# A change to a kernel

A Trainium2 kernel in raw Bass. Each change is traced through the code before it is run; then its result is given, and at the end why.

## The inputs

From the reference program:

~~~python
D_MODEL = 1024
BATCH = 1
SEQ = 256
DEPTH = 2
N_MIXERS = 2
CONV_WIDTH = 3
ATTN_GROUPS = ((128, 1), (512, 4), (2048, 16))
N_GROUPS = len(ATTN_GROUPS)
HEADS_PER_GROUP = 5
HEAD_DIM = 64
ATTN_WIDTH = N_GROUPS * HEADS_PER_GROUP * HEAD_DIM
ROPE_THETA = 10000.0
D_FF = 2816
N_EXPERTS = 8
TOP_K = 2
D_FF_EXPERT = 2816
RMS_EPS = 1e-6
N_EVEN = (DEPTH + 1) // 2
N_ODD = DEPTH // 2
CTX_LEN = 256
GRID_W = 64
N_EVEN_2 = (DEPTH + 1) // 2
N_ODD_2 = DEPTH // 2
EPS = 1e-6
ML_HEADS = 4
ML_DQK = 128
ML_DV = 128
ML_CHUNK = 64
ML_QK_W = ML_HEADS * ML_DQK
ML_W = ML_HEADS * ML_DV
ML_GATES = 4 * ML_HEADS
GLA_HEADS = 4
GLA_DK = 64
GLA_DV = 128
GLA_LR = 16
GLA_TAU = 16.0
GLA_CHUNK = 32
GLA_QK_W = GLA_HEADS * GLA_DK
GLA_W = GLA_HEADS * GLA_DV
MIX_W = ML_W + GLA_W
IN_SIZES = (ML_QK_W, ML_QK_W, ML_W, ML_W, ML_GATES, GLA_QK_W, GLA_QK_W, GLA_W, GLA_W, 2 * GLA_LR)
IN_WIDTH = sum(IN_SIZES)
RW_HEAD = 64
RW_HEADS = D_MODEL // RW_HEAD
RW_DECAY_LR = 64
RW_A_LR = 64
def setup_inputs(seed=0):
    out = dict(first_inputs(seed))
    for name, value in second_inputs(seed + 1).items():
        if name != "x":
            out[name + "_2"] = value
    return out
def setup_inputs(seed=0):
    import zlib
    import numpy as np
    out = dict(_drawn_inputs(seed))
    spreads = {}
    factors = {'ffn_conv_b_2': 6.811,
     'ev_conv_b_2': 33.261,
     'ev_gla_b_2': 4.989,
     'ev_head_g_2': 64.0,
     'rw_w1_2': 8.0,
     'rw_w2_2': 8.0,
     'rw_a0_2': 4.938,
     'rw_a1_2': 5.036,
     'rw_a2_2': 4.935}
    for name, (base, spread) in spreads.items():
        noise = np.random.default_rng([zlib.crc32(name.encode()), seed]).standard_normal(out[name].shape)
        drawn = base * np.exp(spread * noise) if base else spread * noise
        out[name] = jnp.asarray(drawn.astype(out[name].dtype))
    for name, factor in factors.items():
        out[name] = (out[name] * factor).astype(out[name].dtype)
    return out
~~~

## The kernel

This version passes the check below. Parts that the changes do not touch are left out, as marked.

~~~python
import numpy as np
import concourse.bass as bass
from concourse import mybir
F32 = mybir.dt.float32
I32 = mybir.dt.int32
U32 = mybir.dt.uint32
ALU = mybir.AluOpType
ACT = mybir.ActivationFunctionType
AX = mybir.AxisListType
P = 128
D = 1024
KD = D // P
S = 256
T = 2 * S
F = 2816
KF = F // P
NE = 8
# ... lines 18 to 49 left out
        self.sem = nc.alloc_semaphore(name)
# ... lines 51 to 55 left out
        self.sem, self.base = sem, base
    def at(self, n):
        return self.base + n
class Link:
    def __init__(self, signal, eng):
        self.s, self.eng, self.n, self.turn, self.per = signal, eng, 0, None, 0
    def loop(self, turn, per):
        self.turn, self.per, self.start = turn, per, self.n
    def value(self):
        if self.turn is None:
            return self.s.base + self.n
        return self.turn * self.per + (self.s.base + self.n)
# ... lines 68 to 73 left out
    def wait(self):
        self.eng.wait_ge(self.s.sem, self.value())
    def end_loop(self, turns):
        assert self.n - self.start == self.per, f"{self.s.sem}: {self.n - self.start} a turn, not {self.per}"
        self.n = self.start + self.per * turns
        self.turn = None
    def close(self):
        self.s.base += self.n
class Kernel:
    def __init__(self, nc, aps):
# ... lines 84 to 95 left out
        self.ps = nc.alloc_psum_tensor("ps", [P, 8, 512], F32)
        c = lambda i, n=1: self.const[:, i * P:(i + n) * P]
        self.ident, self.ones, self.prot = c(0), c(1), c(2)
# ... lines 99 to 108 left out
        self.mm = sig("matmul_done")
# ... lines 110 to 123 left out
        for name in ("gate_known", "turned", "shifted", "part", "changed", "odd_changed", "summed",
# ... lines 125 to 181 left out
def refill(k, sp, unit_done, n_units, turn=None, per=0, total_units=None, ahead=None, first=0):
    for u in range(first, n_units):
        if turn is None:
# ... lines 185 to 188 left out
        else:
            sp.wait_ge(k.mm.sem, turn * per + k.mm.at(unit_done[u]))
            src = k.a["weights"][bass.ds(turn * n_units + (k.unit + u + RING), 1)].squeeze(0)
        sp.dma_start(k.ring[:, k.slot(u), :], src).then_inc(k.w_in[k.slot(u)], 16)
def gemm(k, pe, n_out, kt, rhs, out, before, signals, first=0, turn=None, rounds=0, plan=None, ada=None, ready=None):
    for i in range(first, first + n_out * kt):
# ... lines 195 to 197 left out
        if p == 0 or i == first:
            need = k.landed(at)
            pe.wait_ge(k.w_in[k.slot(at)], need if turn is None else turn * (16 * rounds) + need)
# ... lines 201 to 204 left out
        mm = pe.matmul(out(o), lhsT=k.ring[:, k.slot(at), p * P:(p + 1) * P], rhs=rhs(kk),
                       start=kk == 0, stop=kk == kt - 1)
# ... lines 207 to 211 left out
class Modulation:
    def __init__(self, k, groups, c, width, bank):
        self.k, self.groups, self.c, self.width, self.bank = k, groups, c, width, bank
        self.units = groups * KD // 4
        self.at = 7 if width == 1 else width * (groups - 1)
# ... lines 217 to 226 left out
        o, half = divmod(v, 2)
# ... lines 228 to 289 left out
class Finish:
    def __init__(self, k, ada, rows, tail):
        self.k, self.ada, self.rows, self.tail = k, ada, rows, tail
        self.copied, self.turned, self.taken = (k.shared("modulation_" + n, 1) for n in ("copied", "turned", "taken"))
        self.n = ada.width * ada.groups
    def scalar(self, act):
        act.activation(self.rows, self.k.ps[:, self.ada.bank, :], ACT.Copy).then_inc(self.copied.sem, 1)
    def tensor(self, pe):
# ... lines 298 to 304 left out
        mm.then_inc(self.turned.sem, 1)
    def vector(self, dve):
        k = self.k
        link = Link(k.dvel, dve)
        dve.wait_ge(self.turned.sem, self.turned.at(1))
# ... lines 310 to 323 left out
def finish1(k, ada, i, rows, late=None):
    def tail(dve, link, columns):
# ... lines 326 to 329 left out
        own = min(ada.groups, 6)
# ... lines 331 to 347 left out
def ada1(k, bank, groups=6):
    return Modulation(k, groups, 0, 1, bank)
def ada2(k, bank):
    return Modulation(k, 12, 8, 2, bank)
class Rms:
# ... lines 353 to 377 left out
    def to_all(self, pe):
        pe.wait_ge(self.inverse.sem, self.inverse.at(1))
        for b in self.blocks:
            mm = pe.matmul(self.k.ps[:, self.SPREAD, b * P:(b + 1) * P], lhsT=self.r[:, b:b + 1].to_broadcast([P, P]),
                           rhs=self.k.ident, start=True, stop=True)
# ... lines 383 to 431 left out
        self.before, self.Y, self.n = before, Y, cols.stop - cols.start
# ... lines 433 to 470 left out
        self.before = Rms(k, "beside", (2, 3), 400)
# ... lines 472 to 686 left out
class Seven:
# ... lines 688 to 698 left out
        self.S = [take(4 * WIDE).rearrange("p (s n) -> p s n", s=4) for _ in range(2)]
# ... lines 700 to 710 left out
    def products(self, pe, u, first_free, sums_done):
        k, S, T, B, done = self.k, self.S[u % 2], self.T, self.B, self.done
        A = self.quarter(u)
# ... lines 714 to 719 left out
        after = lambda name, u: pe.wait_ge(k.dve.sem, k.dve.at(done[name, u]))
        pe.wait_ge(k.w_in[k.slot(place)], k.landed(place))
        first_free(u)
        product(A(1, 1), B(1, 1), self.FIRST, True, False)
# ... lines 724 to 730 left out
        product(A(1, 2), B(2, 1), self.FIRST, False, True)
        after("U3", u)
        product(A(2, 2), T[4], self.SEVENTH, False, True)
# ... lines 734 to 746 left out
    def sums(self, dve, u):
        k, S, done = self.k, self.S[u % 2], self.done
        A = self.quarter(u)
# ... lines 750 to 753 left out
        dve.tensor_tensor(S[:, 0, :], A(2, 1), A(2, 2), ALU.add).then_inc(k.dve.sem, 1)
        dve.tensor_tensor(S[:, 2, :], A(1, 1), A(2, 1), ALU.subtract).then_inc(k.dve.sem, 1)
        dve.wait_ge(k.dve.sem, k.dve.at(done["S1", u]))
        dve.tensor_tensor(S[:, 1, :], S[:, 0, :], A(1, 1), ALU.subtract).then_inc(k.dve.sem, 1)
        dve.wait_ge(k.dve.sem, k.dve.at(done["S2", u]))
        dve.tensor_tensor(S[:, 3, :], A(1, 2), S[:, 1, :], ALU.subtract).then_inc(k.dve.sem, 1)
# ... lines 760 to 776 left out
def stage_swiglu(k, i, ada, pre, rms, finishes):
# ... lines 778 to 782 left out
    A = k.W[:, 0:KF * S].rearrange("p (o t) -> p o t", o=KF)
    sil = k.W[:, KF * S:(KF + 2) * S].rearrange("p (o t) -> p o t", o=2)
    down0 = 2 * KF
    done = {("A", 0): 9}
# ... lines 787 to 791 left out
    for u in range(1, KF):
        for name, v in [("U2", u), ("U3", u), ("C22", u)] + [("A", u - 1)] * (u > 1) + \
# ... lines 794 to 798 left out
    done["C21", 0] = done["C12", 0] = done["A", 0]
    done["first", 0] = 1
    done["A", KF - 1] = n + 1
    acts = done["half", KF - 1] = 3 * KF - 2
    dves = done["A", KF - 1]
    seven = Seven(k, p, k.H[:, :, LAT], S, 7680, done)
    ends = [sum(m.units for m in ada.each[:n + 1]) - 1 for n in range(3)]
    turn = {next(u for u in range(KF) if p.at(u) > p.place[1, ends[n]]): n for n in range(2)}
    with nc.Block() as block:
# ... lines 808 to 811 left out
        def _(pe):
# ... lines 813 to 819 left out
            for u in range(1, KF):
# ... lines 821 to 823 left out
                if u in turn:
                    finishes[turn[u]].tensor(pe)
# ... lines 826 to 829 left out
            gemm(k, pe, 8, KF, lambda kk: A[:, kk, :], lambda o: k.ps[:, o % 4, 0:S],
                 before_down, signals, first=down0 * KD, plan=p, ada=ada)
        @block.scalar
        def _(act):
# ... lines 834 to 840 left out
            for u in range(1, KF):
# ... lines 842 to 844 left out
                if u in turn:
                    act.wait_ge(k.mm.sem, k.mm.at(unit_done[p.place[1, ends[turn[u]]]]))
                    finishes[turn[u]].scalar(act)
                seven.product_done(act, u, seven.P2)
                if u >= 2:
                    act.wait_ge(k.dve.sem, k.dve.at(done["A", u - 2]))
# ... lines 851 to 862 left out
        def _(dve):
            def gated(u):
                dve.wait_ge(k.act.sem, k.act.at(done["half", u]))
# ... lines 866 to 872 left out
                dve.tensor_tensor(A[:, u, :], up, sil[:, u % 2, :], ALU.mult).then_inc(k.dve.sem, 1)
# ... lines 874 to 879 left out
            for u in range(1, KF):
# ... lines 881 to 886 left out
                if u in turn:
                    finishes[turn[u]].vector(dve)
# ... lines 889 to 900 left out
def stage_attention(k, pre):
    nc = k.nc
    W = k.W
# ... lines 904 to 1049 left out
    with nc.Block() as block:
# ... lines 1051 to 1083 left out
        def _(pe):
            def turn(h):
                pe.wait_ge(k.dve.sem, k.dve.at(1 + 2 * h + 2))
                if h >= 2:
                    pe.wait_ge(k.act.sem, k.act.at(1 + h - 1))
                for sb in range(2):
                    for b in range(2):
                        mm = pe.transpose(k.ps[:, h % 2, sb * S + b * P:sb * S + (b + 1) * P],
                                          Pm[:, h, b, sb * P:(sb + 1) * P], k.ident)
                mm.then_inc(k.mm.sem, 1)
# ... lines 1094 to 1102 left out
            turn(0)
            for h in range(NHEAD):
                if h + 1 < NHEAD:
                    turn(h + 1)
# ... lines 1107 to 1118 left out
class Moe:
    def __init__(self, k):
        W = k.W
        self.Ht = W[:, 0:2048].rearrange("p (b d) -> p b d", b=2)
        self.A = W[:, 2048:10496].rearrange("p (f r n) -> p f r n", f=KF, r=3)
# ... lines 1124 to 1126 left out
        self.back = W[:, 15104:15872].rearrange("p (r t) -> p r t", r=3)
        free = k.H[:, :, :].rearrange("p k t -> p (k t)")
        self.Y = free[:, 0:3 * D].rearrange("p (r d) -> p r d", r=3)
        self.G = free[:, 3 * D:3 * D + 3 * S].rearrange("p (r f) -> p r f", r=3)
# ... lines 1131 to 1138 left out
CHUNKS = F // S
# ... lines 1140 to 1142 left out
MM_TURNED = [3 * c + 6 for c in range(CHUNKS - 1)] + [3 * CHUNKS + 1]
MM_UNIT = [2, 3] + [3 * c + 1 + h for c in range(1, CHUNKS) for h in range(2)]
MM_BACK, MM_OUT = 3 * CHUNKS + 2, 3 * CHUNKS + 2 + KF // 2
MM_UNIT += [MM_BACK + u + 1 for u in range(KF // 2)]
MM_SLOT = MM_OUT + KD
DVE_A = 2 + 2 * CHUNKS
DVE_SLOT = DVE_A + KD
ACT_SLOT = 2 + CHUNKS + 3
def stage_router(k, moe, pre):
# ... lines 1152 to 1155 left out
    with nc.Block() as block:
# ... lines 1157 to 1160 left out
        def _(pe):
# ... lines 1162 to 1169 left out
            for b in range(2):
                for kk in range(KD):
                    mm = pe.transpose(k.ps[:, 4 + 2 * b + kk // 4, (kk % 4) * P:(kk % 4 + 1) * P],
                                      k.H[:, kk, S + b * P:S + (b + 1) * P], k.ident)
# ... lines 1174 to 1234 left out
def gates_and_rest(k, moe, dve):
# ... lines 1236 to 1247 left out
    over, score, down = sm[:, 24:40], sm[:, 70:78], sm[:, 40:56]
    link(dve.tensor_scalar(over[:, 0:NE], moe.tokens, float(FIRST), None, ALU.is_gt))
    link(dve.tensor_scalar(over[:, NE:2 * NE], moe.tokens, float(FIRST + P), None, ALU.is_gt))
    link(dve.tensor_scalar(down, columns[:, 0:2 * NE], -1.0, 2.0 * NE, ALU.mult, ALU.add))
    link(dve.tensor_tensor(down, down, over, ALU.mult))
    link(dve.max(score, down))
# ... lines 1254 to 1265 left out
class Slot:
    def __init__(self, k, moe, turn, mm, act, dve, weights, landed):
        self.k, self.moe, self.turn = k, moe, turn
        self.mm, self.act, self.dve = mm, act, dve
        self.weights, self.landed = weights, landed
        W = k.W
        self.A = W[:, 2048:4864].rearrange("p (f n) -> p f n", f=KF)
# ... lines 1273 to 1276 left out
        self.back = W[:, 7424:7680]
        self.G = W[:, 7680:8192].rearrange("p (i f) -> p i f", i=2)
    def value(self, s, n):
        per = {id(self.mm): MM_SLOT, id(self.act): ACT_SLOT, id(self.dve): DVE_SLOT}[id(s)]
        return self.turn * per + (s.base + n)
    def multiplied(self, c):
        return 3 if c == 0 else 2 * c + 2
    def tensor(self, pe):
        k, moe = self.k, self.moe
        ps = k.ps
        def turn(c):
            pe.wait_ge(self.dve.sem, self.value(self.dve, self.multiplied(c)))
            if c >= 2:
                pe.wait_ge(self.dve.sem, self.value(self.dve, 2 * c + 1))
            for i in range(2):
                mm = pe.transpose(ps[:, 2 + c % 2, i * P:(i + 1) * P], self.G[:, c % 2, i * P:(i + 1) * P], k.ident)
            mm.then_inc(self.mm.sem, 1)
# ... lines 1294 to 1300 left out
        for c in range(CHUNKS):
# ... lines 1302 to 1305 left out
                self.landed(pe, u)
                for kk in range(4):
                    mm = pe.matmul(ps[:, c % 2, :], lhsT=self.Hg[:, 4 * half + kk, :],
                                   rhs=self.weights(u)[:, kk * WIDE:(kk + 1) * WIDE],
                                   start=half + kk == 0, stop=half == 1 and kk == 3)
                mm.then_inc(self.mm.sem, 1)
            if c:
                turn(c - 1)
        turn(CHUNKS - 1)
        for b in range(2):
            mm = pe.transpose(ps[:, 4, b * P:(b + 1) * P], self.gated[:, b, :], k.ident)
        mm.then_inc(self.mm.sem, 1)
        pe.wait_ge(self.dve.sem, self.value(self.dve, DVE_A))
        for u in range(KF // 2):
            self.landed(pe, KF + u)
            for f in (2 * u, 2 * u + 1):
                for half in range(2):
                    c = (f % 2) * D + half * 512
                    mm = pe.matmul(ps[:, 6 + half, :], lhsT=self.A[:, f, :], rhs=self.weights(KF + u)[:, c:c + 512],
                                   start=f == 0, stop=f == KF - 1)
            mm.then_inc(self.mm.sem, 1)
        pe.wait_ge(self.act.sem, self.value(self.act, ACT_SLOT))
        for o in range(KD):
            if o >= 4:
                pe.wait_ge(self.dve.sem, self.value(self.dve, DVE_A + o - 3))
            pe.matmul(ps[:, o % 4, 0:S], lhsT=self.Y[:, o * P:(o + 1) * P], rhs=self.back, start=True, stop=True)\
              .then_inc(self.mm.sem, 1)
    def scalar(self, act):
        k = self.k
        act.wait_ge(self.mm.sem, self.value(self.mm, 1))
        for half in range(2):
            act.activation(self.Hg[:, 4 * half:4 * half + 4, :].rearrange("p k n -> p (k n)"), k.ps[:, 4 + half, :],
                           ACT.Copy).then_inc(self.act.sem, 1)
        for c in range(CHUNKS):
            act.wait_ge(self.mm.sem, self.value(self.mm, MM_UNIT[2 * c + 1]))
            if c >= 2:
                act.wait_ge(self.mm.sem, self.value(self.mm, MM_TURNED[c - 2]))
            act.activation(self.G[:, c % 2, :], k.ps[:, c % 2, 0:S], ACT.Silu).then_inc(self.act.sem, 1)
        act.wait_ge(self.mm.sem, self.value(self.mm, MM_BACK))
        act.activation(self.back, k.ps[:, 4, 0:S], ACT.Copy).then_inc(self.act.sem, 1)
        act.wait_ge(self.mm.sem, self.value(self.mm, MM_OUT))
        for half in range(2):
            act.activation(self.Y[:, 512 * half:512 * half + 512], k.ps[:, 6 + half, :], ACT.Copy).then_inc(self.act.sem, 1)
    def vector(self, dve, which, gate):
        k, moe = self.k, self.moe
        for b in range(2):
            rank = moe.rank[:, b, bass.ds(which, 1)]
            ins = dve.tensor_scalar(self.pick[:, b, :], moe.columns[:, FIRST:FIRST + P], rank, None, ALU.is_equal)
            if b == 0:
                ins.then_inc(k.pickl, 1)
        ins.then_inc(self.dve.sem, 1)
        dve.wait_ge(k.pickl, self.turn + (k.pick_base + 1))
        dve.wait_ge(self.dve.sem, self.value(self.dve, 1))
        for b in range(2):
            ins = dve.tensor_scalar(self.gated[:, b, :], self.pick[:, b, :], moe.gates[:, b, bass.ds(which, 1)], None, ALU.mult)
        ins.then_inc(self.dve.sem, 1)
        def copy(c):
            dve.wait_ge(self.mm.sem, self.value(self.mm, MM_TURNED[c]))
            dve.tensor_copy(self.A[:, 2 * c:2 * c + 2, :].rearrange("p f n -> p (f n)"),
                            k.ps[:, 2 + c % 2, 0:S]).then_inc(self.dve.sem, 1)
        for c in range(CHUNKS):
            dve.wait_ge(self.act.sem, self.value(self.act, 2 + c + 1))
            g = self.G[:, c % 2, :]
            dve.tensor_tensor(g, k.ps[:, c % 2, S:2 * S], g, ALU.mult).then_inc(self.dve.sem, 1)
            if c:
                copy(c - 1)
        copy(CHUNKS - 1)
        for o in range(KD):
            dve.wait_ge(self.mm.sem, self.value(self.mm, MM_OUT + o + 1))
            x = k.X[:, o, LAT]
            dve.scalar_tensor_tensor(x, k.ps[:, o % 4, 0:S], gate(o), x, ALU.mult, ALU.add).then_inc(self.dve.sem, 1)
def stage_experts(k, moe, gate):
    nc = k.nc
    ps = k.ps
    unit0 = k.unit
    groups = NE // 4
    BACK = CHUNKS // 2
    sem = {n: k.shared("moe_" + n, 0) for n in (
        "picked", "gated", "gathered", "hg", "up", "silu", "g", "turned", "a", "backs", "back", "down",
        "y_act", "y_dve", "given", "x")}
# ... lines 1386 to 1391 stand in the diff
            for i in range(GROUP_UNITS * groups):
                if k.unit + i + RING >= k.a["weights"].shape[0]:
                    break
                g, n = divmod(i, GROUP_UNITS)
                if n < 8 * CHUNKS:
                    wait(sp, "up", up_at(g, n // 8, n // 4 % 2, 2))
                else:
                    wait(sp, "down", KF // 2 * g + (n - 8 * CHUNKS) // 4 + 1)
                sp.dma_start(k.ring[:, k.slot(i), :], k.a["weights"][k.unit + i + RING]).then_inc(k.w_in[k.slot(i)], 16)
        @block.tensor
        def _(pe):
            def weights(g, u, e):
                at = g * GROUP_UNITS + 4 * u + e
                pe.wait_ge(k.w_in[k.slot(at)], k.landed(at))
                return k.ring[:, k.slot(at), :]
            def gather(g, kk):
                wait(pe, "picked", g + 1)
                if kk >= 2:
                    wait(pe, "hg", KD * g + kk - 1)
                elif g:
                    wait(pe, "a", 3 * CHUNKS * g)
                for b in range(2):
                    mm = pe.matmul(ps[:, 6 + kk % 2, 0:4 * FIRST], lhsT=moe.Ht[:, b, kk * P:(kk + 1) * P],
# ... lines 1415 to 1426 stand in the diff
                if g:
                    wait(pe, "x", KD * g)
                for r in range(3):
                    for b in range(2):
                        mm = pe.transpose(ps[:, 3 + r, b * P:(b + 1) * P], moe.gated[:, b, r, :], k.ident)
                mm.then_inc(sem["backs"].sem, 1)
            def give(g, o):
                wait(pe, "y_act", g + 1)
                wait(pe, "y_dve", g + 1)
                if o >= 2:
                    wait(pe, "x", KD * g + o - 1)
                for r in range(3):
                    mm = pe.matmul(ps[:, 3 + o % 2, 0:S], lhsT=moe.Y[:, r, o * P:(o + 1) * P], rhs=moe.back[:, r, :],
                                   start=r == 0, stop=r == 2)
                mm.then_inc(sem["given"].sem, 1)
            for kk in range(KD):
                gather(0, kk)
            for g in range(groups):
                for c in range(CHUNKS):
                    for half in range(2):
# ... lines 1447 to 1457 stand in the diff
                                if c == 0 and r == 0:
                                    wait(pe, "hg", KD * g + kt + 1)
                                for e, first, n, at in ROUNDS[r]:
                                    mm = pe.matmul(ps[at:at + n, r, :], lhsT=moe.Hg[:, kt, FIRST * e + first:FIRST * e + first + n],
# ... lines 1462 to 1496 stand in the diff
        def _(act):
            def hg(g):
                for kk in range(KD):
                    wait(act, "gathered", KD * g + kk + 1)
                    act.activation(moe.Hg[:, kk, :], ps[:, 6 + kk % 2, 0:4 * FIRST], ACT.Copy).then_inc(sem["hg"].sem, 1)
            hg(0)
# ... lines 1503 to 1512 stand in the diff
                            for b in range(3):
                                act.activation(moe.back[:, b, :], ps[:, 3 + b, 0:S], ACT.Copy).then_inc(sem["back"].sem, 1)
                if g + 1 < groups:
                    hg(g + 1)
                wait(act, "down", KF // 2 * (g + 1))
                for r in range(3):
                    ins = act.activation(moe.Y[:, r, 512:1024], ps[:, r, :], ACT.Copy)
                ins.then_inc(sem["y_act"].sem, 1)
        @block.vector
        def _(dve):
            def pick(g):
                if g:
                    wait(dve, "gathered", KD * g)
                for e in range(4):
                    for b in range(2):
                        ins = dve.tensor_scalar(moe.pick[:, b, e, :], moe.columns[:, 0:FIRST],
                                                moe.rank[:, b, 4 * g + e:4 * g + e + 1], None, ALU.is_equal)
                ins.then_inc(sem["picked"].sem, 1)
            def gated(g):
                wait(dve, "picked", g + 1)
                if g:
                    wait(dve, "backs", g)
                for r in range(3):
                    for e, first, n, at in ROUNDS[r]:
                        for b in range(2):
                            ins = dve.tensor_scalar(moe.gated[:, b, r, at:at + n], moe.pick[:, b, e, first:first + n],
# ... lines 1539 to 1547 stand in the diff
                x = k.X[:, o, LAT]
                dve.scalar_tensor_tensor(x, ps[:, 3 + o % 2, 0:S], gate(o), x, ALU.mult, ALU.add).then_inc(sem["x"].sem, 1)
            pick(0)
            gates_and_rest(k, moe, dve)
            gated(0)
# ... lines 1553 to 1568 stand in the diff
                wait(dve, "down", KF // 2 * (g + 1))
                for r in range(3):
                    ins = dve.tensor_copy(moe.Y[:, r, 0:512], ps[:, 3 + r, :])
                ins.then_inc(sem["y_dve"].sem, 1)
            for o in range(KD):
                take(groups - 1, o)
    k.unit += GROUP_UNITS * groups
    return unit0
def stage_second_slots(k, moe, gate, unit0):
    nc = k.nc
    mm, act_s, dve_s = k.mm2, k.act2, k.dve2
    uses = [len(range(s, EXPERT_UNITS, 4)) for s in range(4)]
    side = k.W[:, 8192:16384].rearrange("p (s n) -> p s n", s=4)
    def landed(eng, u, t):
        eng.wait_ge(k.side_in[u % 4], t * (16 * uses[u % 4]) + 16 * (u // 4 + 1))
    slot = lambda t: Slot(k, moe, t, mm, act_s, dve_s, lambda u: side[:, u % 4, :], lambda eng, u: landed(eng, u, t))
    def turns(eng, body, last=lambda: None):
        n = eng.value_load(moe.n_over[0:1, 0:1], min_val=0, max_val=5)
        with eng.If(n > 0):
            with eng.Fori(0, n) as t:
                body(t)
                eng.wait_ge(dve_s.sem, slot(t).value(dve_s, DVE_SLOT))
                last()
    with nc.Block() as block:
        @block.sync
        def _(sp):
            def body(t):
                first = sp.value_load(moe.over_unit[0:1, bass.ds(t, 1)], min_val=0, max_val=GROUP_UNITS + 3)
                for u in range(EXPERT_UNITS):
                    if u >= 4:
                        sp.wait_ge(mm.sem, slot(t).value(mm, MM_UNIT[u - 4]))
                    sp.dma_start(side[:, u % 4, :], k.a["weights"][bass.ds(first + (unit0 + 4 * u), 1)].squeeze(0))\
                      .then_inc(k.side_in[u % 4], 16)
            turns(sp, body, last=lambda: sp.sem_inc(k.turns_over, 1))
        @block.tensor
        def _(pe):
            turns(pe, lambda t: slot(t).tensor(pe))
        @block.scalar
        def _(act):
            turns(act, lambda t: slot(t).scalar(act))
        @block.vector
        def _(dve):
            turns(dve, lambda t: slot(t).vector(
                dve, dve.value_load(moe.over[0:1, bass.ds(t, 1)], min_val=0, max_val=2 * NE - 1), gate))
def stage_square(k, cols, Y, gate, rms):
    nc = k.nc
    n = cols.stop - cols.start
    unit_done, out_done, signals, total = plan([i // KD for i in range(8 * KD)])
    with nc.Block() as block:
        @block.sync
        def _(sp):
            refill(k, sp, unit_done, U_SQ)
        @block.tensor
        def _(pe):
            def before(o):
                if o >= 4:
                    pe.wait_ge(k.act.sem, k.act.at(o - 3))
            gemm(k, pe, 8, KD, lambda kk: k.H[:, kk, cols], lambda o: k.ps[:, o % 4, 0:n], before, signals)
        @block.vector
        def _(dve):
            gate.vector(dve)
        @block.gpsimd
        def _(pool):
            rms.add(pool)
        @block.scalar
        def _(act):
            for o in range(8):
                act.wait_ge(k.mm.sem, k.mm.at(out_done[o]))
                rms.square(act, o, k.ps[:, o % 4, 0:n])
                gate.out(act, Y, o, k.ps[:, o % 4, 0:n]).then_inc(k.act.sem, 1)
    k.mm.base += total
    k.act.base += 8
    k.unit += U_SQ
def stage_conv_ffn(k, layer, cols, Y, ada, pre, rms, finish=None):
    nc = k.nc
    n = cols.stop - cols.start
    both = n == T
    A = k.W[:, 0:KF * n].rearrange("p (o t) -> p o t", o=KF)
    conv = k.W[:, 15360:15360 + 2 * T].rearrange("p (b t) -> p b t", b=2)
    owner = [t // KD for t in range(2 * KF * KD)] + [2 * KF + t // KF for t in range(KD * KF)]
# ... lines 1649 to 1654 left out
    def up(dve, f):
        dve.wait_ge(k.mm.sem, k.mm.at(out_done[2 * f + 1]))
        dve.wait_ge(k.act.sem, k.act.at(f + 1))
        dve.tensor_tensor(A[:, f, :], k.ps[:, (2 * f + 1) % 4, 0:n], conv[:, f % 2, 0:n],
                          ALU.mult).then_inc(k.dve.sem, 1)
    with nc.Block() as block:
# ... lines 1661 to 1664 left out
        def _(pe):
# ... lines 1666 to 1678 left out
            gemm(k, pe, 8, KF, lambda kk: A[:, kk, :], lambda o: k.ps[:, o % 4, 0:n], before_down,
# ... lines 1680 to 1743 left out
class Even:
    def __init__(self, k):
        W = k.W
# ... lines 1747 to 1759 left out
        self.rows, self.w2, self.I, self.F, self.e, self.B = (self.gate[:, i, :] for i in range(6))
        self.L = [[free(0), free(1)], [free(2), free(3)]]
def stage_even_project(k, ev, pre):
# ... lines 1763 to 1770 left out
    ps = k.ps
    conv = range(1, 9)
    R = slice(0, 48)
    sem = {n: nc.alloc_semaphore("even_" + n) for n in (
        "w2_in", "rows", "picked", "apart", "la", "abs", "exp", "ln", "conv", "gates", "decays", "turned", "turned_out",
        "taken", "dve", "values")}
    with nc.Block() as block:
# ... lines 1778 to 1783 left out
        def _(pe):
# ... lines 1785 to 1790 left out
            def before(o):
# ... lines 1792 to 1797 left out
                if o == 2:
                    pe.wait_ge(sem["rows"], 1)
                    pe.matmul(ps[0:64, 4, :], lhsT=k.ident[:, 64:128], rhs=ev.rows, start=True, stop=True)
                    pe.matmul(ps[0:48, 5, :], lhsT=k.ident[:, 80:128], rhs=ev.rows, start=True, stop=True).then_inc(sem["picked"], 1)
# ... lines 1802 to 1806 left out
                elif o == 12:
                    pe.wait_ge(sem["gates"], 1)
                    pe.wait_ge(sem["decays"], 2)
                    for i, x in enumerate((ev.I, ev.B)):
                        for b in range(NB):
                            mm = pe.transpose(ps[:, 6, i * 256 + b * 64:i * 256 + b * 64 + 64], x[0:64, b * P:(b + 1) * P],
                                              k.ident[0:64, 0:64])
                    mm.then_inc(sem["turned"], 1)
# ... lines 1815 to 1896 left out
        def _(act):
# ... lines 1898 to 1921 left out
            for o in range(9, n_out):
                if o == 12:
                    act.wait_ge(sem["turned"], 1)
# ... lines 1925 to 1952 left out
class Mix:
    READY = U_SQ
    def __init__(self, k):
# ... lines 1956 to 1962 left out
        self.A = [slots[3][:, 0:1280], slots[4][:, 0:1280]]
# ... lines 1964 to 1974 left out
def stage_even_mix(k, ev, done):
    nc = k.nc
    ps = k.ps
# ... lines 1978 to 1991 left out
    sem = {n: nc.alloc_semaphore("mix_" + n) for n in (
        "mask_in", "ones", "gram", "init", "d", "e", "k", "q", "p", "cp", "off", "fb", "whole", "masked", "diag", "st", "st_out",
        "a", "av", "y", "gav", "gy", "sq", "var", "root", "rstd", "scaled_act", "scaled_pool", "turned", "gated", "dve", "again")}
# ... lines 1995 to 2002 left out
    with nc.Block() as block:
# ... lines 2004 to 2012 left out
        def _(pe):
            def forget(u):
# ... lines 2015 to 2018 left out
                pe.matmul(ps[:, u % 2, :], lhsT=k.ident[0:64, r:r + 1].to_broadcast([64, P]), rhs=ev.Fg[0:64, :],
                          start=True, stop=True, skip_group_check=True).then_inc(sem["fb"], 1)
            def mask(u):
                pe.wait_ge(sem["mask_in"], 16)
                pe.wait_ge(sem["whole"], u + 1)
                pe.matmul(ps[:, u % 2, :].rearrange("p (b t) -> p b t", b=NB), lhsT=k.ident,
# ... lines 2025 to 2035 left out
            def values(u, a):
# ... lines 2037 to 2042 left out
                for t in (2 * a, 2 * a + 1):
                    s_of = [s for s in range(NB) if (s, t) in A_AT[z]]
                    for s in s_of:
                        at = A_AT[z][s, t]
                        mm = pe.matmul(ps[:, 2 + a, 129 * (t % 2):129 * (t % 2) + 129], lhsT=mx.A[u % 2][:, at:at + P],
# ... lines 2048 to 2101 left out
            def turn(i):
                if i >= 2:
                    pe.wait_ge(sem["gated"], i - 1)
                if i == 0:
                    pe.wait_ge(sem["diag"], UNITS)
                pe.wait_ge(sem["scaled_pool" if i in BY_POOL else "scaled_act"], scaled_before(i) + 1)
                for t in range(NB):
                    mm = pe.transpose(ps[:, i % 2, block_at(t)], ev.qk[:, order[i], block_at(t)], k.ident)
                mm.then_inc(sem["turned"], 1)
# ... lines 2111 to 2140 left out
            for i in range(len(order)):
                turn(i)
        @block.scalar
        def _(act):
            def decay(n):
                j, l, z = steps[n]
                C, E, D = ev.C[j][z], mx.E[n % 2], mx.D[n % 2]
# ... lines 2148 to 2172 left out
            def whole(u):
# ... lines 2174 to 2177 left out
                for s, a, b, at in WHOLE[z]:
                    ins = act.activation(mx.A[u % 2][:, at:at + b - a], ps[:, u % 2, a:b], ACT.Exp, bias=ev.c[:, s, z, h:h + 1])
                ins.then_inc(sem["whole"], 1)
            def diag(u):
                h, z = divmod(u, 2)
                act.wait_ge(sem["masked"], u + 1)
                for s in range(NB):
                    at = A_AT[z][s, s]
                    ins = act.activation(mx.A[u % 2][:, at:at + P], ps[:, u % 2, block_at(s)], ACT.Exp, bias=ev.c[:, s, z, h:h + 1])
# ... lines 2187 to 2285 left out
        def _(dve):
# ... lines 2287 to 2291 left out
            def initial(j):
                dve.wait_ge(sem["gram"], j + 1)
                for h in range(2):
                    bank = (5 + h) if j == 0 else (7, 3)[h]
                    ins = dve.scalar_tensor_tensor(mx.acc[j][h].rearrange("p (b t) -> p b t", b=NB),
                                                   ps[:, bank, :].rearrange("p (b t) -> p b t", b=NB), 2.0,
                                                   k.ident.unsqueeze(1).to_broadcast([P, NB, P]), ALU.mult, ALU.mult)
# ... lines 2299 to 2328 left out
            def weigh(u, i):
# ... lines 2330 to 2334 left out
                x = mx.A[u % 2][:, a:a + n]
# ... lines 2336 to 2367 left out
            def gated(i):
                dve.wait_ge(sem["turned"], i + 1)
# ... lines 2370 to 2406 left out
    both = slice(0, T)
# ... lines 2408 to 2421 left out
def stage_rwkv_project(k, pre):
# ... lines 2423 to 2431 left out
    turned, shifted = k.shared("turned", KD), k.shared("shifted", 2 * KD)
    with nc.Block() as block:
# ... lines 2434 to 2450 left out
        def _(dve):
            pre.vector(dve)
            def shift(i):
# ... lines 2454 to 2462 left out
                dve.wait_ge(turned.sem, turned.at(i + 1))
# ... lines 2464 to 2469 left out
            for i in range(KD + 2):
                if i < KD:
                    pre.ready(dve, i)
                    dve.tensor_scalar(XX[:, i, :], k.H[:, i, :], -1.0, None, ALU.mult).then_inc(turned.sem, 1)
# ... lines 2474 to 2509 left out
class Scan:
    TILES = 8
    SA, U, Y = (3, 4), (5, 6), 7
    def __init__(self, k):
# ... lines 2514 to 2530 left out
        self.G = two(lambda: w(16))
# ... lines 2532 to 2569 left out
def stage_rwkv(k):
# ... lines 2571 to 2576 left out
    sem = {n: nc.alloc_semaphore("rwkv_" + n) for n in (
        "set_up", "masks_in", "low", "mean", "gate", "vtok", "sums", "norm", "rest", "gram", "tok", "gram_r", "kav", "t", "m", "wt",
        "s", "u", "v", "y_state", "y_first", "y", "y_out", "squares", "sa", "sigmoid", "tk", "gate_out", "vtok_out", "d_squares", "roots", "exp", "tok_out",
        "kav_out", "t_out", "wt_out", "dve", "hat", "d", "rk", "guarded", "inverse", "scanned", "kk", "ab", "r", "lk", "bv", "fin", "bkr",
        "m0", "mt", "ot")}
    tile_in = [k.ctx_in, k.lat_in]
    ps = k.ps
# ... lines 2584 to 2603 left out
    with nc.Block() as block:
# ... lines 2605 to 2615 left out
        def _(pe):
# ... lines 2617 to 2641 left out
            def step_a(s, i):
# ... lines 2643 to 2651 left out
                if i < 7:
                    for z, h in both:
                        pe.matmul(ps[half(h), sc.U[z], 0:CH], lhsT=k.ident[half(h), half(h)], rhs=hat[half(h), z, :],
# ... lines 2655 to 2700 left out
            for j in range(TILES + 2):
# ... lines 2702 to 2718 left out
                if prep:
# ... lines 2720 to 2722 left out
                    for b in range(4):
                        mm = pe.transpose(ps[:, 2, P * b:P * b + P], rkv[:, 2, P * b:P * b + P], k.ident)
# ... lines 2725 to 2745 left out
                if prep:
                    pe.wait_ge(sem["gate_out"], j + 1)
                    for b in range(4):
                        for h in range(2):
                            mm = pe.matmul(ps[half(h), 1, P * b:P * b + P], lhsT=sc.small[2][:, 2 * b + h:2 * b + h + 1].to_broadcast([P, CH]),
                                           rhs=k.ident, start=True, stop=True)
                    mm.then_inc(sem["norm"], 1)
                    pe.wait_ge(sem["vtok_out"], j + 1)
                if q >= 0:
                    for b in range(2):
                        for h in range(2):
                            n = 8 + 2 * b + h
                            mm = pe.matmul(ps[half(h), 2, P * b:P * b + P], lhsT=sc.small[2][:, n:n + 1].to_broadcast([P, CH]),
                                           rhs=k.ident, start=True, stop=True)
# ... lines 2760 to 2780 left out
                for z in range(2):
                    if prep:
                        for n, (x, bank) in enumerate(zip((sc.At[z], sc.BK[z][:, 0, :], sc.BK[z][:, 1, :]), ((1, 2, 0), (0, 1, 2))[z])):
# ... lines 2784 to 2789 left out
                            for b in range(4):
                                mm = pe.transpose(ps[:, bank, P * b:P * b + P], x[:, P * b:P * b + P], k.ident)
# ... lines 2792 to 2861 left out
        def _(act):
# ... lines 2863 to 2872 left out
            for j in range(TILES + 2):
# ... lines 2874 to 2903 left out
                if prep:
# ... lines 2905 to 2912 left out
                    for z in range(2):
                        act.activation(sc.G[j % 2][:, 8 * z:8 * z + 8].unsqueeze(2), chunks8(sc.cum[z])[:, :, CH:CH + 1], ACT.Exp,
# ... lines 2915 to 2953 left out
        def _(dve):
# ... lines 2955 to 2959 left out
            def next_state(s, i):
                if 0 <= s < TILES:
# ... lines 2962 to 2965 left out
                    g = sc.G[s % 2][:, a:b + 1:b - a].unsqueeze(2).to_broadcast([P, 2, CH])
# ... lines 2967 to 3093 left out
    moe = Moe(k)
# ... lines 3095 to 3143 left out
def layout(i):
# ... lines 3145 to 3152 left out
    for g in range(NE // 4):
# ... lines 3154 to 3156 left out
        down = i["moe_w_down"][0, e].reshape(4, KF // 2, 2, P, D).transpose(1, 0, 3, 2, 4)
        parts += [up.reshape(-1, P, UT * P), down.reshape(-1, P, UT * P)]
# ... lines 3159 to 3247 left out
~~~

## The check

Each version is built for the chip and then run in the instruction-level simulator with its race detector on. The run must end, and the outputs must be finite and agree with the reference within bounds. A version can fail by a data race, a semaphore race, a deadlock, NaN or inf, wrong values, a read of memory that it has not written, or a refusal by the build. The simulator fills memory that was never written with NaN and refuses most reads of bytes that still belong to an earlier tile.

## Change 1, to the kernel above

~~~diff
--- before.py
+++ after.py
@@ -1386,6 +1386,7 @@
     wait = lambda eng, name, n: eng.wait_ge(sem[name].sem, n)
     up_at = lambda g, c, half, r: 6 * (CHUNKS * g + c) + 3 * half + r + 1
     nth = lambda g, c, r: 3 * (CHUNKS * g + c) + r
+    g_at = lambda g, c, r: nth(g, c, r) + 1
     with nc.Block() as block:
         @block.sync
         def _(sp):
@@ -1415,12 +1416,12 @@
                                    rhs=moe.pick[:, b, :, :].rearrange("p e n -> p (e n)"), start=b == 0, stop=b == 1)
                 mm.then_inc(sem["gathered"].sem, 1)
             def turn(g, c, r):
-                n = nth(g, c, r)
-                wait(pe, "g", n + 1)
-                if c or r >= 2:
-                    wait(pe, "a", n - 1)
+                wait(pe, "g", g_at(g, c, r))
+                if c:
+                    wait(pe, "a", nth(g, c - 1, max(r, 1)) + 1)
                 for i in range(2):
-                    mm = pe.transpose(ps[:, 6 + n % 2, i * P:(i + 1) * P], moe.G[:, r, i * P:(i + 1) * P], k.ident)
+                    mm = pe.transpose(ps[:, 6 + r // 2, S * (r % 2) + i * P:S * (r % 2) + (i + 1) * P],
+                                      moe.G[:, r, i * P:(i + 1) * P], k.ident)
                 mm.then_inc(sem["turned"].sem, 1)
             def turn_back(g):
                 wait(pe, "gated", g + 1)
@@ -1447,11 +1448,11 @@
                         w = {}
                         for r in range(3):
                             if half == 0 and c:
-                                wait(pe, "g", nth(g, c - 1, r) + 1)
+                                wait(pe, "g", g_at(g, c - 1, r))
                             elif half == 0 and g and r == 0:
                                 wait(pe, "y_act", g)
                             for e, *_ in ROUNDS[r]:
-                                if r < 2:
+                                if e not in w:
                                     w[e] = weights(g, 2 * c + half, e)
                             for kk in range(4):
                                 kt = 4 * half + kk
@@ -1462,35 +1463,35 @@
                                                    rhs=w[e][:, kk * WIDE:(kk + 1) * WIDE], start=kt == 0, stop=kt == KD - 1,
                                                    skip_group_check=True)
                             mm.then_inc(sem["up"].sem, 1)
-                            if half == 0 and r == 0 and c:
-                                turn(g, c - 1, 2)
-                            if half == 0 and r == 1 and c == BACK:
-                                turn_back(g)
-                            if half == 0 and r and g and 1 <= c <= 4:
-                                give(g - 1, 2 * c - 3 + r)
-                            if half == 1 and r:
-                                turn(g, c, r - 1)
+                            if half == 0 and r == 1 and c:
+                                for back in range(3):
+                                    turn(g, c - 1, back)
+                                if c == BACK:
+                                    turn_back(g)
+                                if g and c <= 4:
+                                    give(g - 1, 2 * c - 2)
+                                    give(g - 1, 2 * c - 1)
                 wait(pe, "back", 3 * (g + 1))
                 for u in range(KF // 2):
                     w = [weights(g, KF + u, e) for e in range(4)]
-                    for f in (2 * u, 2 * u + 1):
-                        if f % 2 == 0:
-                            wait(pe, "a", nth(g, u, 2) + 1)
-                        for r in range(3):
+                    wait(pe, "a", nth(g, u, 2) + 1)
+                    for r in ((0, 1, 2), (2, 0, 1))[u % 2]:
+                        for f in (2 * u, 2 * u + 1):
                             for half in range(2):
                                 if f == 0 and half == 1:
-                                    wait(pe, "g", nth(g, CHUNKS - 1, r) + 1)
+                                    wait(pe, "g", g_at(g, CHUNKS - 1, r))
                                 at = (f % 2) * D + half * 512
                                 for e, first, n, to in ROUNDS[r]:
                                     mm = pe.matmul(ps[to:to + n, 3 - 3 * half + r, :], lhsT=moe.A[:, f, r, to:to + n],
                                                    rhs=w[e][:, at:at + 512], start=f == 0, stop=f == KF - 1,
                                                    skip_group_check=True)
-                        if f % 2:
-                            mm.then_inc(sem["down"].sem, 1)
-                        if f == 2:
-                            turn(g, CHUNKS - 1, 2)
-                        if g + 1 < groups and f % 2 == 0 and 4 <= f < 4 + 2 * KD:
-                            gather(g + 1, f // 2 - 2)
+                        if u == 0 and r == 1:
+                            for back in range(3):
+                                turn(g, CHUNKS - 1, back)
+                    mm.then_inc(sem["down"].sem, 1)
+                    if g + 1 < groups and u in (2, 4, 6, 8):
+                        gather(g + 1, u - 2)
+                        gather(g + 1, u - 1)
             for o in range(KD):
                 give(groups - 1, o)
         @block.scalar
@@ -1503,10 +1504,9 @@
             for g in range(groups):
                 for c in range(CHUNKS):
                     for r in range(3):
-                        n = nth(g, c, r)
                         wait(act, "up", up_at(g, c, 1, r))
-                        if n >= 3:
-                            wait(act, "turned", n - 2)
+                        if c or g:
+                            wait(act, "turned", nth(g, c - 1, r) + 1)
                         act.activation(moe.G[:, r, :], ps[:, r, 0:S], ACT.Silu).then_inc(sem["silu"].sem, 1)
                         if c == BACK and r == 0:
                             wait(act, "backs", g + 1)
@@ -1539,9 +1539,9 @@
                                                     moe.gates[:, b, 4 * g + e:4 * g + e + 1], None, ALU.mult)
                 ins.then_inc(sem["gated"].sem, 1)
             def copy(g, c, r):
-                n = nth(g, c, r)
-                wait(dve, "turned", n + 1)
-                dve.tensor_copy(moe.A[:, 2 * c:2 * c + 2, r, :], ps[:, 6 + n % 2, 0:S].rearrange("p (f n) -> p f n", f=2))\
+                wait(dve, "turned", nth(g, c, max(r, 1)) + 1)
+                dve.tensor_copy(moe.A[:, 2 * c:2 * c + 2, r, :],
+                                ps[:, 6 + r // 2, S * (r % 2):S * (r % 2) + S].rearrange("p (f n) -> p f n", f=2))\
                    .then_inc(sem["a"].sem, 1)
             def take(g, o):
                 wait(dve, "given", KD * g + o + 1)
@@ -1553,16 +1553,16 @@
             for g in range(groups):
                 for c in range(CHUNKS):
                     if c:
-                        copy(g, c - 1, 2)
+                        for r in range(3):
+                            copy(g, c - 1, r)
                     if g and 1 <= c <= 4:
                         take(g - 1, 2 * c - 2)
                         take(g - 1, 2 * c - 1)
                     for r in range(3):
-                        wait(dve, "silu", nth(g, c, r) + 1)
+                        wait(dve, "silu", g_at(g, c, r))
                         dve.tensor_tensor(moe.G[:, r, :], ps[:, r, S:2 * S], moe.G[:, r, :], ALU.mult).then_inc(sem["g"].sem, 1)
-                        if r:
-                            copy(g, c, r - 1)
-                copy(g, CHUNKS - 1, 2)
+                for r in range(3):
+                    copy(g, CHUNKS - 1, r)
                 if g + 1 < groups:
                     pick(g + 1)
                     gated(g + 1)
~~~

### Trace

1. The diff, in order.
 - New lambda `g_at(g,c,r) = nth+1`.
 - `turn`: the transposes move from bank `6 + n % 2` to bank `6 + r//2`, columns `S*(r%2)`. The `a` wait changes.
 - Up loop: `g_at` is used; weights are fetched on `e not in w`. Turns, `turn_back` and `give` now all stand in half 0, after r == 1.
 - Down loop: the `a` wait moves to the top of u, r goes outside f in an order that alternates, three turns sit at u == 0, r == 1, and gathers come in pairs at u = 2, 4, 6, 8.
 - Scalar: the wait on `turned` before silu changes.
 - Vector: `copy` has a new source and wait; three copies stand at the head of each chunk and three after the loop.

2. Numbers: CHUNKS = 2816/256 = 11, BACK = 5, KF//2 = 11, groups = 2, nth(g,c,r) = 33g+3c+r. PSUM banks: up writes 0..2, down 0..5, `turn_back` 3..5, `give` 3..4, `gather` and `turn` 6..7.

3. Two transposed blocks in bank 6. r=0 takes columns 0..255, r=1 columns 256..511, and r=2 takes bank 7 columns 0..255. Each fits its 2 KiB bank. Can the vector engine read r=0 while PE writes r=1 in the same bank, the collision the Trainium skill's PSUM page describes? `copy` waits `turned >= nth(g, c, max(r, 1)) + 1`; copy(0,0,0) waits for 2, which is after turn r=1. The next PE write to bank 6 is turn(c+1,0), which waits `a >= nth(g, c, 1) + 1`, so both bank 6 copies are done. Turn r=2 runs beside them, but in bank 7, and its own wait for c+1 covers copy(c,2). The second transpose's `first_mm` clears written bits and not data, and nothing accumulates there. Closed.

4. `turn` with c == 0 has no `a` wait. Banks 6 and 7 were last read by `hg`. PE passes `wait(pe, "hg", KD * g + kt + 1)` for kt 0..7 in chunk 0, r 0, hence hg >= 8g+8 before turn(g,0,0), which now runs in chunk 1. For g=1, the copies of group 0 were covered by `wait(pe, "a", 3 * CHUNKS * g)` = 33 in gather(1,0) and gather(1,1). Closed.

5. moe.G reuse. Silu(g,c,r) waits `turned >= nth(g, c-1, r)+1`. First: g=0,c=0 has no wait and no earlier turn in this stage. Middle: c=5,r=1 waits nth(0,4,1)+1 = 14, the turn that read G[1]. At g=1,c=0,r=2: nth(1,-1,2)+1 = 33, the last turn of group 0. The index -1 gives the intended value. The multiply into G precedes the turn through `g_at`. Closed.

6. Is there a cycle around a middle chunk, c=5, g=0?
 - PE half 0 r=0 waits g(4,0), r=1 waits g(4,1), then turns wait g(4,0..2) and a up to nth(3,2)+1 = 12.
 - Vector iteration 4 does copies (3,*) first; these need turned 12, given by PE in chunk 4. It then multiplies (4,*), needing silu(4,*), which needs up(4,1,*) and turned(3,*).
 - All stand earlier in PE order. Iteration 5 then copies (4,*) after these turns.
 - Scalar after silu(5,0) waits backs 1, issued by `turn_back` in chunk 5 half 0, before up(5,1,0).
 No cycle.

7. `give` and `take`, g=1. Chunk 1 issues give(0,0), give(0,1): no x wait, but y_act and y_dve 1, so banks 3..4 are free of the Y copy. Chunk 4 issues give(0,6), waiting x 5, and give(0,7), waiting x 6; takes 0..5 are in vector iterations 1..3. Vector iteration 4 copies (3,*) then takes 6 and 7; PE turns chunk 3 before these gives. `turn_back(1)` at chunk 5 waits x 8, reached in iteration 4. moe.back is rewritten only after `backs` 2, issued later on PE than every give of group 0, and MATMULs complete in program order by the tensor engine page. Closed.

8. Weights. Previously the dictionary was filled only for r < 2, yet every round read `w[e]`; so rounds 0 and 1 name all experts needed. `w = {}` is made anew for each half, so `e not in w` waits once for each expert before its first use. The refill waits on `up_at(..., 2)`, still the last round of the half. Closed.

9. Down loop. Per bank the order is still f=0 for all experts, then f=1, and so on: with r outside f, each (r, half) bank sees 2u then 2u+1. In u=0 the starts in a bank precede every f=1 accumulation there, so no `first_mm` clears an open sum that it did not clear before. Banks 0..2 at f == 0, half == 1 wait g_at(g,10,r); banks 3..5 rest on `back` 3(g+1). The inc on `down` is on the last matmul of u, whichever r that is; `mm` in `turn` is local. One inc for each u, 11 a group.

10. Does PE at u starve for `a`? u=0 needs a = nth(g,0,2)+1. The final turns at u=0 need a up to nth(g,9,2)+1; vector iteration 10 makes those copies from the turns PE did in chunk 10. u=9 needs the same. u=10 needs nth(g,10,2)+1 = 33(g+1), from the copies after the vector loop, fed by the turns at u=0. The final turns use banks 6..7 while down uses 0..5. Closed.

11. Gathers of group 1: u=2 gives kk 0,1; u=4: 2,3; 6: 4,5; 8: 6,7, all eight. gather(1,0) waits picked 2; vector reaches `pick(1)` after copy(0,10,*), already possible. gather kk=3 waits hg 8+2 = 10; scalar is in hg(1) by then, after its last silu, whose turned wait is 30 at most. Scalar then waits down 11. No cycle. Hg is overwritten only after all up matmuls of group 0.

12. moe.A in group 1: copy(1,0,r) waits turned 35 or 36, on PE after every down matmul of group 0, so no reader remains. Within a group A is read only under the `a` wait at the top of u. Each PSUM source slice is contiguous fp32 and 256 columns, viewed as 2 by 128; legal for the vector engine.

13. Totals for each semaphore are unchanged: turned, a, g and silu 66, down 22, given and x 16. Each of those touched has one incrementing engine. The removed `n` in scalar and `copy` has no remaining printed use.

14. The riskiest access is the vector engine's read of bank 6 with two blocks turned into it. `max(r, 1)` in both the `turned` and the `a` waits closes it from both sides. No fault was found; the forecast is that the version passes.

Verdict before the run: it passes the check (chance of passing: 93 in 100).

### Result

The version passed the check. It also gave the right result on a Trainium2 chip.

## Why change 1 passed

A near version failed with a data race:

~~~text
PsumBankConflict: PSUM bank conflict (core 0): DVE READ(ps) and the earlier PE WRITE(ps) both use PSUM bank 6, partitions 0-31, and nothing orders them: the earlier instruction is PE instruction #2017 and engine DVE is only synchronized with PE instructions through #2015.
Prior Instruction I-5682 :  PE Matmult out=[dt.float32@ps_set+3456:[[4096, 128], [1, 128]]] in=[dt.float32@const_set:[[2336, 128], [1, 128]], dt.float32@H_set+3456:[[4096, 128], [1, 128]]] start_tensor_calc=True stop_tensor_calc=True is_transpose=True tile_size=(128, 128) tile_position=(0, 0)  update:S[moe_turned]++1
[cut]
~~~

From that version to this one:

~~~diff
--- before.py
+++ after.py
@@ -1419,5 +1419,5 @@
                 wait(pe, "g", g_at(g, c, r))
                 if c:
-                    wait(pe, "a", nth(g, c - 1, r) + 1)
+                    wait(pe, "a", nth(g, c - 1, max(r, 1)) + 1)
                 for i in range(2):
                     mm = pe.transpose(ps[:, 6 + r // 2, S * (r % 2) + i * P:S * (r % 2) + (i + 1) * P],
@@ -1540,5 +1540,5 @@
                 ins.then_inc(sem["gated"].sem, 1)
             def copy(g, c, r):
-                wait(dve, "turned", nth(g, c, r) + 1)
+                wait(dve, "turned", nth(g, c, max(r, 1)) + 1)
                 dve.tensor_copy(moe.A[:, 2 * c:2 * c + 2, r, :],
                                 ps[:, 6 + r // 2, S * (r % 2):S * (r % 2) + S].rearrange("p (f n) -> p f n", f=2))\
~~~

Bank 6 now holds two blocks. `ps[:, 6 + r // 2, S * (r % 2) + i * P:...]` puts r=0 in columns 0 to 255 and r=1 in columns 256 to 511. PE goes on to r=1 while DVE could already copy r=0. The Trainium skill's PSUM page states the rule that decides the case, and the message enforces it: accesses by two engines to one bank and quadrant must be ordered, even at disjoint columns.

`wait(dve, "turned", nth(g, c, max(r, 1)) + 1)` keeps it: the first copy waits for 2, so both turns into bank 6 are complete. In the other direction, `wait(pe, "a", nth(g, c - 1, max(r, 1)) + 1)` holds the next chunk's r=0 turn until both copies have read the bank.

The near version waited for `nth(g, c, r) + 1` in `copy`. Its message names PE #2017, with DVE synchronized only through #2015. The write lies at `ps_set+3456` = 6·512 + 256 + 128 and reads `H_set+3456` = 3·1024 + 256 + 128, which is the second transpose of r=1. #2015 is then likely the last transpose of r=0, and the read likely `copy` with r=0. The near version's `a` wait in `turn` does not itself cover the reverse pair, but `wait(pe, "g", g_at(g, c, r))` does: DVE issues the multiplies of chunk c only after all three copies of chunk c-1. The message reports only the first direction, and the `max` in `turn` was not run alone.

The trace in hindsight. The forecast was right, and for the real cause. Step 3 decided it: it asked whether DVE could read r=0 while PE writes r=1 in the same bank, and closed both directions with the two `max(r, 1)` waits. The near version's message is the failure of the first direction.

Recounted: 2, 14, 33, 12, 10, 30, 35 or 36, and the totals 66, 22 and 16.

Step 8 rests on `ROUNDS`, whose definition is left out; it inferred from the old `r < 2` that rounds 0 and 1 name every expert. The pass agrees with that. The simulator and chip results also bear out steps 6, 10 and 11, which found no deadlock.

To carry over. When a change packs two PE outputs into one PSUM bank and quadrant that another engine reads, check that each reader waits for the last write there, not just its own block, or that PE holds the later write until the read is done. Check too that the first rewrite waits for the last read of any block there.
